# A change to a kernel

A Trainium2 kernel in Tile for eight cores. Each change is traced through the code before it is run; then its result is given, and at the end why.

## The inputs

From the reference program:

~~~python
D_MODEL = 2048
BATCH = 1
SEQ = 256
DEPTH = 2
CHUNK = 64
Q_BLOCK = 128
N_MIXERS = 2
N_ATTN_LAYERS = (DEPTH + 1) // 2
N_GDN_LAYERS = DEPTH // 2
RMS_EPS = 1e-6
DIFF_HEADS = D_MODEL // 256
DIFF_HEAD_DIM = 128
DIFF_QK_DIM = 2 * DIFF_HEADS * DIFF_HEAD_DIM
DIFF_V_DIM = DIFF_HEADS * 2 * DIFF_HEAD_DIM
LAMBDA_STD = 0.1
GDN_HEAD_DIM = 128
GDN_QK_HEADS = D_MODEL // 128
GDN_V_HEADS = 2 * GDN_QK_HEADS
GDN_REPEAT = GDN_V_HEADS // GDN_QK_HEADS
GDN_KEY_DIM = GDN_QK_HEADS * GDN_HEAD_DIM
GDN_VALUE_DIM = GDN_V_HEADS * GDN_HEAD_DIM
GDN_CONV = 4
GDN_IN_DIM = 2 * GDN_KEY_DIM + 2 * GDN_VALUE_DIM + 2 * GDN_V_HEADS
D_FF = ((8 * D_MODEL // 3 + 127) // 128) * 128
FFN_CONV = 3
kernel_name = 'hybrid_diffattn_gdn_convffn'
~~~

The reference program's inputs, by name, type and shape, before any split over the cores:

~~~text
x: bfloat16 [1, 256, 2048]
mixer_norm: bfloat16 [2, 2048]
ffn_norm: bfloat16 [2, 2048]
diff_w_qkv: bfloat16 [1, 2048, 6144]
diff_q_norm: bfloat16 [1, 128]
diff_k_norm: bfloat16 [1, 128]
diff_lambda_q1: bfloat16 [1, 128]
diff_lambda_k1: bfloat16 [1, 128]
diff_lambda_q2: bfloat16 [1, 128]
diff_lambda_k2: bfloat16 [1, 128]
diff_subln: bfloat16 [1, 256]
diff_w_o: bfloat16 [1, 2048, 2048]
gdn_w_in: bfloat16 [1, 2048, 12352]
gdn_conv_w: bfloat16 [1, 4, 8192]
gdn_A_log: bfloat16 [1, 32]
gdn_dt_bias: bfloat16 [1, 32]
gdn_norm: bfloat16 [1, 128]
gdn_w_out: bfloat16 [1, 4096, 2048]
ffn_w_up: bfloat16 [2, 2048, 11008]
ffn_conv_w: bfloat16 [2, 3, 11008]
ffn_conv_b: bfloat16 [2, 11008]
ffn_w_down: bfloat16 [2, 5504, 2048]
~~~

## The kernel

This version passes the check below. Parts that the changes do not touch are left out, as marked.

~~~python
import numpy as np
import ml_dtypes
from concourse import mybir
import concourse.bass as bass
A = mybir.AluOpType
F = mybir.ActivationFunctionType
BF = mybir.dt.bfloat16
FH = mybir.dt.float16
FP = mybir.dt.float32
X_ = mybir.AxisListType.X
AXES = ("core_a", "core_b", "hbm")
def input_shard_spec():
    return {
        "diff_w_o": (None, None, AXES),
        "ffn_w_down": (None, None, AXES),
        "gdn_w_out": (None, None, AXES),
        "ffn_norm": (None, AXES),
    }
def _consts():
    j = np.arange(128)[:, None]
    i = np.arange(128)[None, :]
    us = (j < i).astype(np.float32)
# ... lines 23 to 26 left out
    cb = np.concatenate([np.eye(128), us, -30000.0 * (j > i), m32, m32.T, o64.T, o128.T, np.tile(np.eye(32), (4, 1)), ui], axis=1).astype(ml_dtypes.bfloat16)
# ... lines 28 to 35 left out
def kernel(tc, ins, outs):
    nc = tc.nc
    V, S, T, P = nc.vector, nc.scalar, nc.tensor, nc.gpsimd
    GRP = [list(range(8))]
# ... lines 40 to 47 left out
    def nosync(a, b):
        tc.add_manual_dep(a.ins, b.ins.name,
                          mybir.DependencyInfo(mybir.DependencyClass.NoSync, mybir.DependencyReason.DATA), reason="order")
    def table(name):
        p = S.preload_act_table_set(name)
        for u in tab["users"]:
            nosync(p, u)
        tab["pre"], tab["users"] = p, []
    def tact(*a, **k):
        i = S.activation(*a, **k)
        nosync(i, tab["pre"])
        tab["users"].append(i)
        return i
    def wdma(o, i):
        d = nc.sync.dma_start(out=o, in_=i)
        if gate[0] is not None:
            tc.add_manual_dep(d.ins, gate[0].ins.name,
                              mybir.DependencyInfo(mybir.DependencyClass.Sync, mybir.DependencyReason.DATA),
                              reason="gate")
    with tc.sbuf_pool(name="sb", bufs=1) as pool, tc.psum_pool(name="pp", bufs=1) as pp:
        def sb(name, shape, dt=BF):
            return pool.tile(shape, dt, name=name)
        def bk(i, name, shape=(128, 512), dt=FP):
            return pp.tile(list(shape), dt, name=name, tag="b%d" % i, bufs=1)
# ... lines 72 to 74 left out
        WZ = sb("WZ", [128, 16, 512])
        UP = sb("UP", [128, 16, 1392])
        DN = sb("DN", [128, 6, 8, 256])
        BIG = sb("BIG", [128, 6, 8, 256])
        XTS = [sb("XT", [128, 2, 8, 256]), B1[:, 8192:12288].rearrange("p (a r c) -> p a r c", a=2, r=8)]
        XT = XTS[1]
# ... lines 81 to 96 left out
        wba = sb("wba", [128, 16, 8])
# ... lines 98 to 127 left out
        for n, nm in enumerate(("q1", "k1", "q2", "k2")):
# ... lines 129 to 145 left out
        UPALL = [(n, j, g) for j in range(2) for n, gs in (("A", (0, 1)), ("B", (0, 1)), ("R", (0,))) for g in gs]
        def load_up(l, parts=UPALL):
            d = ins["ffn_w_up"][l].rearrange("(r j p) c -> j p r c", p=128, j=2)
            u = UP[:].rearrange("p (r j) c -> j p r c", j=2)
            for n, j, g in parts:
                if n == "R":
                    wdma(u[j][:, :, 688:752], d[j][:, :, bass.ds(pid * 688 + 6128, 64)])
                    continue
                rs = slice(g * 4, g * 4 + 4)
                for c0, c1, o, dd in (((0, 384, 0, 0), (0, 384, 752, 5504)) if n == "A" else
                                      ((384, 688, 0, 0), (384, 640, 752, 5504))):
                    wdma(u[j][:, rs, o + c0:o + c1], d[j][:, rs, bass.ds(pid * 688 + dd + c0, c1 - c0)])
        def load_dn(l, pieces=(0, 1, 2, 3, 4, 5)):
            d = ins["ffn_w_down"][l].rearrange("(r q) c -> r q c", q=688)
            for t in pieces:
                if t == 5:
                    for r in range(8):
                        wdma(DN[r * 16:(r + 1) * 16, 5, 0:3, :], d[r, 640:688, :].rearrange("(c p) n -> p c n", p=16))
                    continue
                for rg in range(2):
                    rs = slice(rg * 4, rg * 4 + 4)
                    wdma(DN[:, t, rs, :], d[rs, t * 128:(t + 1) * 128, :].rearrange("r p c -> p r c"))
        win = ins["gdn_w_in"][0].rearrange("(k p) c -> p k c", p=128)
        def load_small(n):
            with nc.allow_non_contiguous_dma("gates"):
                if n == 0:
                    wdma(wba[:, :, 0:4], win[:, :, bass.ds(pid * 4 + 12288, 4)])
                    return
                wdma(wba[:, :, 4:8], win[:, :, bass.ds(pid * 4 + 12320, 4)])
                wdma(adt[:, 0, :], ins["gdn_A_log"][0:1, bass.ds(pid * 4, 4)].partition_broadcast(128))
                wdma(adt[:, 1, :], ins["gdn_dt_bias"][0:1, bass.ds(pid * 4, 4)].partition_broadcast(128))
# ... lines 177 to 184 left out
        V.tensor_copy(C0[:], ps[:, 0:16])
        def split(nm, v, shape):
            t = sb(nm, [128, 2] + shape)
            V.tensor_copy(t[:, 0], v)
            V.tensor_tensor(t[:, 1], v, t[:, 0], op=A.subtract)
            return t
# ... lines 191 to 195 left out
        def dsb(shape, dt=BF):
            n = int(np.prod(shape)) * (2 if dt == FP else 1)
            v = dnf[:, dno[0]:dno[0] + n]
            dno[0] += n
            if dt != BF:
                v = v.bitcast(dt)
            return v
# ... lines 203 to 237 left out
        def proj(n, ks):
            for k in ks:
                for t in range(2):
                    if n == 2:
                        l_, r_ = h0[:, k, t * 128:(t + 1) * 128], wqkv[:, k, 512:768]
                    else:
                        l_, r_ = wqkv[:, k, n * 256 + t * 128:n * 256 + (t + 1) * 128], h0[:, k, :]
                    T.matmul(pqkv[n][:, t * 256:(t + 1) * 256], l_, r_, start=(k == 0 and t == 0), stop=(k == 15),
                             skip_group_check=True)
# ... lines 247 to 297 left out
        QB = ((1, slice(128, 384)), (0, slice(0, 128)))
# ... lines 299 to 334 left out
        def warm(n):
            for _ in range(n):
                T.matmul(pwarm[:], identb, wqkv[:, 0, 0:512], start=True, stop=True)
        oT = sb("oT", [128, 2, 256])
        def block(outs_, n):
            c = tc.collective(replica_groups=GRP, shared_outs=outs_, sems=n)
            return c, c.__enter__()
        def xouts(z):
            return [XTS[z][:, 0], XTS[z][:, 1], stalls[z][:]]
        blk, cc = block([BIG[:, 0], BIG[:, 1]] + xouts(0), 5)
        if True:
# ... lines 346 to 362 left out
            for t in (1, 0):
                cc.wait_inc(cc.sems[1 - t], 16, acquire=[BIG[:, t]])
        table("silu_and_others")
        warm(5)
# ... lines 367 to 369 left out
        for n in range(7):
            lo = n * 128 if n < 5 else (624 if n == 5 else 560)
            w = 64 if n == 5 else 128
            T.transpose(pc[0:w, n * 16:(n + 1) * 16], V2[:, lo:lo + w], identb[0:16, 0:16])
        V.tensor_copy(C2[:, 0:5, :], pc[:, 0:80].rearrange("p (a b) -> p a b", b=16))
# ... lines 375 to 379 left out
        V.tensor_copy(C3[:], pc3[:, 0:32].rearrange("p (a b) -> p a b", b=4))
        wqk = B3[:].rearrange("p (k c) -> p k c", k=16)
        wv = B1[:, 0:8192].rearrange("p (k c) -> p k c", k=16)
        wout = B2[:].rearrange("p (k c) -> p k c", k=32)
        wout_d = ins["gdn_w_out"][0].rearrange("(k p) c -> p k c", p=128)
        def load_qk(n):
            for kg in range(4):
                ks = slice(kg * 4, kg * 4 + 4)
                wdma(wqk[:, ks, n * 256:(n + 1) * 256], win[:, ks, bass.ds(pid * 256 + n * 2048, 256)])
        def load_v(kgs=(0, 1, 2, 3)):
            for kg in kgs:
                ks = slice(kg * 4, kg * 4 + 4)
                wdma(wv[:, ks, :], win[:, ks, bass.ds(pid * 512 + 4096, 512)])
        def load_z():
            for kg in range(4):
                ks = slice(kg * 4, kg * 4 + 4)
                wdma(WZ[:, ks, :], win[:, ks, bass.ds(pid * 512 + 8192, 512)])
        def load_wout():
            for kg in range(4):
                wdma(wout[:, kg * 8:kg * 8 + 8, :], wout_d[:, kg * 8:kg * 8 + 8, :])
        def hook_a(i):
            gate[0] = i
            load_up(0, UPALL[5:])
        def hook_up0(i):
            gate[0] = i
            load_dn(0)
        def hook_b(i):
            gate[0] = i
            load_qk(1)
        def hook_q(i):
            gate[0] = i
            load_qk(0)
            wdma(cb[:, 128:1056], cbd[:, 128:1056])
            stq.append(i)
        stq = []
        xo = sb("xo", [128, 2, 256], FP)
        xg = sb("xg", [128, 2, 256])
        xog = sb("xog", [128, 2, 256], FP)
        sq = sb("sq", [128, 2, 256])
        st = sb("st", [128, 2], FP)
        stsum = sb("stsum", [128, 2], FP)
        rT = sb("rT", [128, 2], FP)
        rB = sb("rB", [128, 256], FP)
        def mix_down(cc, sems, z, nm, ktiles, gcol, first, early_a=None, early_b=None, hook=None, hook_at=0, hook2=None, hook3=None):
            pms = [bk(6 + m, "pd%s%d" % (nm, m), (128, 256)) for m in range(2)]
            seen = [0, 0]
            tot = [sum(1 for q in ktiles if q[0] == m) for m in range(2)]
            XT, stall = XTS[z], stalls[z]
            if True:
                if first:
                    for m in range(2):
                        for t in range(2):
                            T.matmul(pms[m][:, t * 128:(t + 1) * 128], xown[:, t, m * 128:(m + 1) * 128], identb,
                                     start=(t == 0), stop=False, skip_group_check=True)
                def flush(m):
                    pm = pms[m]
                    if first:
                        i_ = V.tensor_scalar(xg[:, m, :], pm[:], gcol[m], None, op0=A.mult)
                        if hook2 and m == 1:
                            hook2(i_)
                    else:
                        V.scalar_tensor_tensor(xg[:, m, :], pm[:], gcol[m], xog[:, m, :], op0=A.mult, op1=A.add)
                    cc.remote_dma_broadcast_einops(XT[:, m], xg[:, m, :], remote_sem=sems[m], repeat="R p f -> S p R f")
                    if first:
                        S.activation(xo[:, m, :], pm[:], F.Copy)
                    else:
                        V.tensor_tensor(xo[:, m, :], pm[:], xo[:, m, :], op=A.add)
                    S.activation(sq[:, m, :], xo[:, m, :], F.Square)
                for (m, w, a, ts_) in ktiles:
                    i_ = T.matmul(pms[m][:, ts_], w[:, m * 128:(m + 1) * 128], a, start=(seen[m] == 0 and not first),
                             stop=(seen[m] == tot[m] - 1), skip_group_check=True)
                    if hook and m == 0 and seen[m] == hook_at:
                        hook(i_)
                    seen[m] += 1
                    if seen[m] == tot[m]:
                        flush(m)
                cc.wait_inc(sems[0], 16, acquire=[XT[:, 0]])
                if early_a:
                    early_a()
                pst = bk(6, "pst" + nm)
                for m in range(2):
                    for t in range(2):
                        T.matmul(pst[:, t:t + 1], sq[:, m, t * 128:(t + 1) * 128], onesb[:, 0:1],
                                 start=(m == 0 and t == 0), stop=(m == 1 and t == 1), skip_group_check=True)
                i_ = V.tensor_copy(st[:], pst[:, 0:2])
                if hook3:
                    hook3(i_)
                cc.remote_dma_broadcast_einops(stall[:], st[:], remote_sem=sems[2], repeat="R p f -> S p R f")
                if early_b:
                    early_b()
                cc.wait_inc(sems[1], 16, acquire=[XT[:, 1]])
                cc.wait_inc(sems[2], 16, acquire=[stall[:]])
        def next_xog(gcol):
            for m in range(2):
                S.activation(xog[:, m, :], xo[:, m, :], F.Copy, scale=gcol[m])
        def rstd_tok(z, hook=None):
            i_ = V.tensor_reduce(stsum[:], stalls[z][:].rearrange("p r t -> p t r"), X_, A.add)
            if hook:
                hook(i_)
            V.tensor_scalar(stsum[:], stsum[:], 1.0 / 2048, 1e-6, op0=A.mult, op1=A.add)
            return P.tensor_tensor(rT[:], stsum[:], nhalf[:, 0:2], op=A.pow)
        def rstd_row(nm):
            pr = bk(7, "pr" + nm)
            for t in range(2):
                i_ = T.matmul(pr[:, t * 128:(t + 1) * 128], rT[:, t:t + 1].broadcast_to([128, 128]), identf,
                         start=(t == 0), stop=(t == 1), skip_group_check=True)
            S.activation(rB[:], pr[:, 0:256], F.Copy)
            return i_
# ... lines 488 to 494 left out
        class Up:
            def __init__(self, l, nm):
                self.l, self.nm = l, nm
                self.banks = None
            def run(self, t, j):
# ... lines 500 to 504 left out
                for r in range(8):
                    k = r * 2 + j
                    for s in range(2 if t < 5 else 1):
                        lh = UP[:, k, s * 752 + t * 128: s * 752 + (t + 1) * 128] if t < 5 else UP[:, k, 624:752]
                        i_ = T.matmul(bank[:, s * 256:(s + 1) * 256], lh, XTS[0][:, j, r, :],
                                      start=(j == 0 and r == 0 and s == 0), stop=(j == 1 and r == 7),
                                      skip_group_check=True)
            def early_a(self):
                self.run(0, 0)
            def early_b(self):
                for t in range(1, 6):
                    self.run(t, 0)
            def finish(self, cc, hook=None, hook2=None):
                if True:
                    for t in range(6):
# ... lines 520 to 527 left out
                        if t >= 2:
                            cc.wait_inc(cc.sems[t - 2], 16, acquire=[BIG[:, t - 2]])
                    cc.wait_inc(cc.sems[4], 16, acquire=[BIG[:, 4]])
                    cc.wait_inc(cc.sems[5], 16, acquire=[BIG[:, 5, 0:3]])
            def evac(self, t, z, cc):
                l, bank = self.l, self.banks[t]
                u, a2, a1, a0 = ub[:, z], tb[:, z], tc1[:, z], tc0[:, z]
                if t < 5:
# ... lines 536 to 549 left out
                    V.tensor_tensor(act[:, t, :], sil[:, z, :], a2[:, 0], op=A.mult)
                    cc.remote_dma_broadcast_einops(BIG[:, t], act[:, t, :], remote_sem=cc.sems[t], repeat="R p f -> S p R f")
                else:
                    V.tensor_tensor(u[:, 0, 2:258], bank[:, 0:256], rB[:], op=A.mult)
                    for s in (1, 0):
                        p_ = slice(s * 64, s * 64 + 64)
                        col = lambda i: C2[p_, 5 + s, s * 8 + i:s * 8 + i + 1]
                        S.activation(a2[p_, 0], u[p_, 0, 2:258], F.Identity, scale=col(l * 3 + 2), bias=col(6 + l))
                        V.tensor_scalar(a1[p_, 0], u[p_, 0, 1:257], col(l * 3 + 1), None, op0=A.mult)
# ... lines 559 to 562 left out
                    i_ = V.tensor_tensor(act[0:64, t, :], sil[0:64, z, :], a2[0:64, 0], op=A.mult)
                    cc.remote_dma_broadcast_einops(BIG[:, t, 0:3], act[16:64, t, :], remote_sem=cc.sems[t],
                                                   repeat="R (c p) f -> S (R p) c f", sizes={"p": 16})
                    return i_
        def dn_tiles():
            return [(DN[:, t, r, :], BIG[:, t, r, :]) for t in range(6) for r in range(8 if t < 5 else 3)]
        def dn_order():
            a = [(0, n) for n in range(24)] + [(1, n) for n in range(8)] + [(0, n) for n in range(24, 32)]
            a += [(1, n) for n in range(8, 12)] + [(0, n) for n in range(32, 43)]
            return a + [(1, n) for n in range(12, 43)]
        ALL = slice(0, 256)
        acts = [BIG[:, t] if t < 5 else BIG[:, t, 0:3] for t in range(6)]
        def dn_seq():
            ts_ = dn_tiles()
            return [(m, ts_[n][0], ts_[n][1], ALL) for m, n in dn_order()]
        g1 = [C1[:, 12:13], C1[:, 13:14]]
        g2 = [C1[:, 10:11], C1[:, 11:12]]
        up0 = Up(0, "f0")
        mix_down(cc, cc.sems[2:5], 0, "a", [(m, wo[:, r * 2 + j, :], BIG[:, t, r, j * 128:(j + 1) * 128], slice(t * 128, (t + 1) * 128))
                       for m in range(2) for t in (1, 0) for j in range(2) for r in range(8)],
                 [C1[:, 8:9], C1[:, 9:10]], True, up0.early_a, up0.early_b, hook2=hook_a)
        blk.__exit__(None, None, None)
        blk, cc = block(acts + xouts(1), 9)
        up0.finish(cc, hook_up0, hook_b)
        next_xog(g1)
        korder = [r * 2 + j for j in range(2) for r in range(8)]
        XT2 = XTS[1]
        xk = lambda k: XT2[:, k % 2, k // 2, :]
        pair = {}
        def pairmm(nm, w, c0, todo):
            if nm not in pair:
                pair[nm] = bk({"k": 0, "q": 1, "v0": 4, "v1": 5}[nm], "pp" + nm)
            pm = pair[nm]
            for j, r, s_ in todo:
                T.matmul(pm[:, s_ * 256:(s_ + 1) * 256], w[:, r * 2 + j, c0 + s_ * 128:c0 + (s_ + 1) * 128],
                         XT2[:, j, r, :], start=(j == 0 and r == 0 and s_ == 0), stop=(j == 1 and r == 7),
                         skip_group_check=True)
        jrs = lambda js: [(j, r, s_) for j in js for r in range(8) for s_ in range(2)]
        mix_down(cc, cc.sems[6:9], 1, "b", dn_seq(), g1, False, lambda: pairmm("k", wqk, 256, jrs([0])), hook3=hook_q)
        blk.__exit__(None, None, None)
        table("natural_log_exp_and_others")
        bgf = BIG[:].rearrange("p a r c -> p (a r c)")
        m8 = lambda v: v.rearrange("p (m c) -> p m c", m=8)
        N_, NT, XF0, XF1, NO64, NO128, DTF = [m8(bgf[:, i * 1024:(i + 1) * 1024]) for i in range(7)]
        D64 = m8(bgf[:, 7168:7680])
        E64 = m8(bgf[:, 7680:8192])
        TT = m8(bgf[:, 8192:9216])
        Xc0, Xc1, XTc, Sc, Ec, STc, Fc, FTc = [m8(bgf[:, 9216 + i * 256:9472 + i * 256]) for i in range(8)]
        og = bgf[:, 9216:10240].rearrange("p (t h c) -> p t h c", t=2, h=4)
        ogT = bgf[:, 10240:11264].rearrange("p (t c) -> p t c", t=2)
        sgf = bgf[:, 11264:12288].bitcast(FP)
        b3o = [0]
        def gsb(*shape):
            n = int(np.prod(shape))
            v = dnf[:, b3o[0]:b3o[0] + n]
            b3o[0] += n
            if len(shape) == 2:
                return v.rearrange("p (a b) -> p a b", a=shape[0])
            return v.rearrange("p (a b c) -> p a b c", a=shape[0], b=shape[1])
        gu0 = sb("gu", [128, 2, 260], FH)
        gu1 = tb[:].rearrange("p a b c -> p (a b c)")[:, 0:520].rearrange("p (s c) -> p s c", s=2)
# ... lines 624 to 632 left out
        QK = gsb(2, 384)
        KD = gsb(4, 128)
        QD = gsb(4, 384)
# ... lines 636 to 639 left out
        DW = DN[:, 0:2].rearrange("p a r c -> p (a r c)").bitcast(FH).rearrange("p (n t c) -> p n t c", n=8, t=4)
        def diags(ns, eng):
            for n in ns:
                for tap in range(4):
                    i_ = eng.tensor_scalar(DW[:, n, tap, :], identh[:], C3[:, n, tap:tap + 1], None, op0=A.mult)
                    if eng is P:
                        tc.add_manual_dep(i_.ins, stq[0].ins.name,
                                          mybir.DependencyInfo(mybir.DependencyClass.Sync, mybir.DependencyReason.DATA),
                                          reason="after the exchange")
        diags((2, 3), V)
        diags((0, 1), P)
        for v_ in (XF0, XF1, TT, D64, DTF):
            V.memset(v_, 0.0)
        def hook_g(i):
            gate[0] = i
            load_v()
            load_z()
            load_wout()
            load_up(1)
        hook_g(V.tensor_reduce(stsum[:], stalls[1][:].rearrange("p r t -> p t r"), X_, A.add))
        lT = sb("lT", [128, 2], FP)
        tact(lT[:], stsum[:], F.Ln, scale=1.0 / 2048, bias=epst[:])
        tact(rT[:], lT[:], F.Exp, scale=-0.5)
        pairmm("k", wqk, 256, [(1, r, s_) for s_ in range(2) for r in range(8)])
        prg = bk(7, "prg")
        for t in range(2):
            T.matmul(prg[:, t * 128:(t + 1) * 128], stsum[:, t:t + 1].broadcast_to([128, 128]), identf,
                     start=(t == 0), stop=(t == 1), skip_group_check=True)
        pg = bk(2, "pg")
        for n, k in enumerate(korder):
            for t in range(2):
                T.matmul(pg[:, t * 8:(t + 1) * 8], xk(k)[:, t * 128:(t + 1) * 128], wba[:, k, :],
                         start=(n == 0 and t == 0), stop=(n == 15), skip_group_check=True)
        tact(rB[:], prg[:, 0:256], F.Ln, scale=1.0 / 2048, bias=epst[:])
        tact(rB[:], rB[:], F.Exp, scale=-0.5)
        cvp = bk(3, "cvk")
        def conv_mm(pc_, n, g, s_):
            for tap in range(4):
                T.matmul(pc_[:, s_ * 256:(s_ + 1) * 256], DW[:, n + s_, tap, :], g[:, s_, tap:tap + 256],
                         start=(s_ == 0 and tap == 0), stop=(tap == 3), skip_group_check=True)
        def evac(pm, g, s_):
            V.tensor_tensor(g[:, s_, 3:259], pm[:, s_ * 256:(s_ + 1) * 256], rB[:], op=A.mult)
        for s_ in range(2):
            evac(pair["k"], gu0, s_)
        gy = sb("gy", [128, 2, 8], FP)
        for t in range(2):
            V.tensor_scalar(gy[:, t, :], pg[:, t * 8:(t + 1) * 8], rT[:, t:t + 1], None, op0=A.mult)
        V.tensor_tensor(gy[:, :, 4:8], gy[:, :, 4:8], adt[:, 1:2, :].broadcast_to([128, 2, 4]), op=A.add)
        ge = sb("ge", [128, 2, 8], FP)
        V.tensor_scalar(ge[:, :, 0:4], gy[:, :, 0:4], -80.0, None, op0=A.max)
        V.scalar_tensor_tensor(ge[:, :, 4:8], gy[:, :, 4:8], -1.0, gy[:, :, 4:8], op0=A.mult, op1=A.max)
        ea = sb("ea", [128, 4], FP)
        tact(ge[:], ge[:], F.Exp, scale=-1.0)
        tact(ge[:], ge[:], F.Ln, bias=one1[:])
# ... lines 694 to 699 left out
        fills = []
        def fill(n=None, upto=None):
            while fills and (n is None or n > 0):
                f, c, tag = fills.pop(0)
                f()
                if n is not None:
                    n -= c
                if upto is not None and tag == upto:
                    break
        def later(f, c=1, tag=None):
            fills.append((f, c, tag))
        vq = [[(lambda p=p, q_=q_: pairmm("v%d" % p, wv, 256 * p, [q_])) for q_ in jrs([0, 1])] for p in range(2)]
        for q_ in jrs([0, 1]):
            later(lambda q_=q_: pairmm("q", wqk, 0, [q_]))
        for f in vq[0][:20]:
            later(f)
        fill(8)
        for s_ in range(2):
            conv_mm(cvp, 2, gu0, s_)
        fill(4)
        gsq = sil
        ls = sb("ls", [128, 2, 4], FP)
# ... lines 722 to 724 left out
        for s_ in range(2):
# ... lines 726 to 738 left out
        for p in range(2):
            T.matmul(pG[:, 8:12], ones1, gh[:, p, 0, :], start=False, stop=(p == 1), skip_group_check=True)
        nG = sb("nG", [128, 4, 2], FP)
        V.scalar_tensor_tensor(nG[:].rearrange("p h t -> p t h"), pG[:, 0:8].rearrange("p (t h) -> p t h", t=2), -1.0,
# ... lines 743 to 747 left out
        for hq in range(2):
            pb = bk(4 + hq, "pGb%d" % hq)
            pbs.append(pb)
            for b in range(4):
                h, t = 2 * hq + b // 2, b % 2
                for p in range(2):
                    T.matmul(pb[:, b * 128:(b + 1) * 128], gh[:, p, t, h:h + 1].broadcast_to([128, 128]), utri,
                             start=(b == 0 and p == 0), stop=False, skip_group_check=True)
            pb4 = pb[:].rearrange("p (b c) -> p b c", b=4)
            T.matmul(pb4, identb, negm.unsqueeze(1).broadcast_to([128, 4, 128]), start=False, stop=False, skip_group_check=True)
            for p in range(2):
                T.matmul(pb4, identb, nGh[:, p, hq * 4:hq * 4 + 4].unsqueeze(2).broadcast_to([128, 4, 128]),
                         start=False, stop=(p == 1), skip_group_check=True)
            tact(Dm[:, 2 * hq:2 * hq + 2].rearrange("p h t c -> p (h t c)"), pb[:], F.Exp)
            V.tensor_tensor(DmS[:, 2 * hq:2 * hq + 2].rearrange("p h t c -> p (h t) c"),
# ... lines 763 to 766 left out
        for hq in range(2):
            pk = bk(6 + hq, "pkk%d" % hq)
            T.matmul(pk[:, 0:256], qk[:, 2 + hq, 0:128], qk[:, 2 + hq, :], start=True, stop=True)
            T.matmul(pk[:, 256:384], qk[:, 2 + hq, 128:256], qk[:, 2 + hq, 128:256], start=True, stop=True)
            KKb.append(pk)
        for hq in range(2):
            pk = KKb[hq]
            for t in range(2):
                T.matmul(pls[:, hq * 2 + t:hq * 2 + t + 1], gsq[:, hq, t * 128:(t + 1) * 128], onesb[:, 0:1],
                         start=(hq == 0 and t == 0), stop=(t == 1), skip_group_check=True)
            if hq == 0:
                fill(6)
            V.tensor_scalar(ls[:, :, 2 + hq], pls[:, hq * 2:hq * 2 + 2], 1e-6, None, op0=A.add)
            V.reciprocal(rk2[:, :, hq], ls[:, :, 2 + hq])
            for t, c0 in ((0, 0), (1, 256)):
                V.scalar_tensor_tensor(N_[:, t * 4 + 2 * hq:t * 4 + 2 * hq + 2, :],
                                       pk[:, c0:c0 + 128].unsqueeze(1).broadcast_to([128, 2, 128]), rk2[:, t, hq:hq + 1],
                                       DmS[:, 2 * hq:2 * hq + 2, t, :], op0=A.mult, op1=A.mult)
        pGc = bk(0, "pGc")
        for h in range(4):
            for p in range(2):
                T.matmul(pGc[:, h * 128:(h + 1) * 128], gh[:, p, 1, h:h + 1].broadcast_to([128, 128]), utri,
                         start=(h == 0 and p == 0), stop=(p == 1), skip_group_check=True)
        for h in range(4):
            tact(Dc[:, h, :], pGc[:, h * 128:(h + 1) * 128], F.Exp, bias=nGc[:, h:h + 1])
        fill(28)
        V.tensor_scalar(nrk2[:], rk2[:, 0, :], -1.0, None, op0=A.mult)
        ri = sb("ri", [128, 2, 2], FP)
        lr = sb("lr", [128, 2, 2], FP)
        cs = [0]
        quads = [slice(32 * b, 32 * b + 32) for b in range(4)]
        def chain_ps(dt=FP, n=512):
            cs[0] += 1
            return bk((3, 6, 7)[cs[0] % 3], "ch%d" % cs[0], (128, n), dt)
        def prod(lhs, rhs, w=32):
            p = chain_ps()
            for m in range(8):
                T.matmul(p[:, m * w:(m + 1) * w], lhs[:, m, :], rhs[:, m, :], start=True, stop=True)
            return p[:, 0:8 * w].rearrange("p (m c) -> p m c", m=8)
        def expand(dst, src):
            for b, q_ in enumerate(quads):
                if b == 3:
                    S.activation(dst[q_, :, q_], src[q_], F.Copy)
                else:
                    V.tensor_copy(dst[q_, :, q_], src[q_])
        for q_ in quads:
            V.tensor_scalar(Xc0[q_], N_[q_, :, q_], -1.0, None, op0=A.mult)
        V.transpose(XTc.rearrange("p m c -> p (m c)"), Xc0.rearrange("p m c -> p (m c)"))
        expand(XF0, XTc)
# ... lines 816 to 825 left out
        def conv_later(pc_, n, g, done):
            for s_ in range(2):
                for tap in range(4):
                    def f(s_=s_, tap=tap):
                        T.matmul(pc_[:, s_ * 256:(s_ + 1) * 256], DW[:, n + s_, tap, :], g[:, s_, tap:tap + 256],
                                 start=(s_ == 0 and tap == 0), stop=(tap == 3), skip_group_check=True)
                        if s_ == 1 and tap == 3:
                            done()
                    later(f)
        def q_done():
            tact(qk[:, 0:2, :], cvq[:].rearrange("p (a b) -> p a b", a=2), F.Silu)
            V.tensor_tensor(gsq[:], qk[:, 0:2, :], qk[:, 0:2, :], op=A.mult)
        def pqk(hq):
            pk = bk((1, 0)[hq], "pqk%d" % hq)
            T.matmul(pk[:, 0:256], qk[:, 2 + hq, 0:128], qk[:, hq, :], start=True, stop=True)
            T.matmul(pk[:, 256:384], qk[:, 2 + hq, 128:256], qk[:, hq, 128:256], start=True, stop=True)
            S.activation(QK[:, hq, 0:256], pk[:, 0:256], F.Copy, scale=rk2[:, 0, hq:hq + 1])
            V.tensor_scalar(QK[:, hq, 256:384], pk[:, 256:384], rk2[:, 1, hq:hq + 1], None, op0=A.mult)
            for o, d in ((0, Dm[:, 2 * hq:2 * hq + 2, 0, :]), (128, Dc[:, 2 * hq:2 * hq + 2, :]), (256, Dm[:, 2 * hq:2 * hq + 2, 1, :])):
                (P if o == 128 else V).tensor_tensor(QD[:, hq * 2:hq * 2 + 2, o:o + 128],
                                                     QK[:, hq:hq + 1, o:o + 128].broadcast_to([128, 2, 128]), d, op=A.mult)
        def q_stat():
            pl = bk(2, "plsq")
            for s_ in range(2):
                for t in range(2):
                    T.matmul(pl[:, t * 2 + s_:t * 2 + s_ + 1], gsq[:, s_, t * 128:(t + 1) * 128], onesb[:, 0:1],
                             start=(s_ == 0 and t == 0), stop=(s_ == 1 and t == 1), skip_group_check=True)
            V.tensor_scalar(ls[:, :, 0:2], pl[:, 0:4].rearrange("p (a b) -> p a b", b=2), 1e-6, None, op0=A.add)
            P.tensor_tensor(lr[:], ls[:, :, 0:2], nhalf[:, 0:4].rearrange("p (a b) -> p a b", a=2), op=A.pow)
        def ev2(nm, g):
            def f():
                for s_ in range(2):
                    evac(pair[nm], g, s_)
            return f
        def v_done(p, cv):
            def f():
                tact(vv[:, 2 * p:2 * p + 2, :], cv[0][:].rearrange("p (a b) -> p a b", a=2), F.Silu)
            return f
        def v_tr(p):
            pt = bk(4 + p, "ptv%d" % p, (128, 512), BF)
            for s_ in range(2):
                for t in range(2):
                    T.transpose(pt[:, (t * 2 + s_) * 128:(t * 2 + s_ + 1) * 128], vv[:, 2 * p + s_, t * 128:(t + 1) * 128], identb)
            for t in range(2):
                V.tensor_scalar(vs[:, t, 2 * p:2 * p + 2, :], pt[:, t * 256:(t + 1) * 256].rearrange("p (a b) -> p a b", a=2),
                                ri[:, t, p:p + 1], None, op0=A.mult)
        cvv = [[None], [None]]
        def mk(p, b):
            def f():
                cvv[p][0] = bk(b, "cvv%d" % p)
            return f
        later(ev2("q", gu1), 0)
        conv_later(cvq, 0, gu1, q_done)
        for f in vq[0][20:]:
            later(f)
        later(ev2("v0", gu0), 0)
        later(lambda: pqk(0), 2)
        later(q_stat, 1)
        later(lambda: pqk(1), 2)
        for f in vq[1][:12]:
            later(f)
        class Lazy:
            def __init__(self, b, nm):
                self.b, self.nm, self.t = b, nm, None
            def __getitem__(self, k):
                if self.t is None:
                    self.t = bk(self.b, self.nm)
                return self.t[k]
        cva, cvb = Lazy(2, "cvv0"), Lazy(1, "cvv1")
        conv_later(cva, 4, gu0, v_done(0, [cva]))
        for f in vq[1][12:]:
            later(f)
        later(ev2("v1", gu1), 0)
        later(lambda: v_tr(0), 2)
        ZP = [(t, c, c + 256) for t in range(2) for c in (0, 256)]
        zb = [Lazy(0, "pz0"), Lazy(2, "pz1"), Lazy(7, "pz2"), Lazy(0, "pz3")]
        def zmm(i, n):
            t, c0, c1 = ZP[i]
            k = korder[n]
            T.matmul(zb[i][:, 0:c1 - c0], xk(k)[:, t * 128:(t + 1) * 128], WZ[:, k, c0:c1], start=(n == 0), stop=(n == 15))
            if n == 15:
                tact(zz[:, t, c0:c1], zb[i][:, 0:c1 - c0], F.Silu, scale=rT[:, t:t + 1])
        zu = [(lambda n=n, i=i: zmm(i, n), 1, "z%d" % i if n == 15 else None) for i in range(4) for n in range(16)]
        for u in zu[:10]:
            later(*u)
        conv_later(cvb, 6, gu1, v_done(1, [cvb]))
        for u in zu[10:18]:
            later(*u)
        later(lambda: v_tr(1), 2, "vs")
        for u in zu[18:]:
            later(*u)
        xc, xf = [Xc0, Xc1], [XF0, XF1]
        G_ = 13
        pS = None
        for r in range(4):
            a, b = r % 2, 1 - r % 2
            pX = prod(xf[a], xc[a])
            if r > 0:
                pS = prod(xf[a], Sc)
            S.activation(xc[b], pX, F.Copy)
            V.transpose(XTc.rearrange("p m c -> p (m c)"), xc[b].rearrange("p m c -> p (m c)"))
            expand(xf[b], XTc)
            if r > 0:
                V.tensor_tensor(Sc, Sc, pS, op=A.add)
            if r == 0:
                fill(8)
                pnt = bk(5, "pnt", (128, 1024), BF)
                for m in range(8):
                    T.transpose(pnt[:, m * 128:(m + 1) * 128], N_[:, m, :], identb)
                S.activation(NT, pnt[:].rearrange("p (m c) -> p m c", m=8), F.Copy)
                fill(8)
            else:
                fill(G_)
            if r == 1:
                V.tensor_tensor(NO64, NT, o64t.unsqueeze(1).broadcast_to([128, 8, 128]), op=A.mult)
                V.tensor_tensor(NO128, NT, o128t.unsqueeze(1).broadcast_to([128, 8, 128]), op=A.mult)
        pS = prod(xf[0], Sc)
        V.tensor_tensor(Sc, Sc, pS, op=A.add)
        fill(10)
        pE = prod(NO64, Sc)
        S.activation(Ec, pE, F.Copy)
        V.transpose(STc.rearrange("p m c -> p (m c)"), Sc.rearrange("p m c -> p (m c)"))
        expand(DTF, STc)
        fill(9)
        pF = prod(DTF, Ec)
        S.activation(Fc, pF, F.Copy, scale=-1.0)
        for b, q_ in enumerate(quads):
            c_ = slice(0, 32) if b % 2 == 0 else slice(32, 64)
            if b % 2 == 0:
                P.tensor_copy(D64[q_, :, c_], Sc[q_])
                V.tensor_copy(D64[q_, :, 32:64], Fc[q_])
            else:
                V.tensor_copy(D64[q_, :, c_], Sc[q_])
        V.transpose(FTc.rearrange("p m c -> p (m c)"), Fc.rearrange("p m c -> p (m c)"))
        V.tensor_copy(DTF[32:64, :, 0:32], FTc[0:32])
        V.tensor_copy(DTF[96:128, :, 64:96], FTc[64:96])
        fill(10)
        pE = prod(NO128, D64, 64)
        S.activation(E64, pE, F.Copy)
        V.tensor_copy(TT[0:64, :, 0:64], D64[0:64])
        V.tensor_copy(TT[64:128, :, 64:128], D64[64:128])
        fill(9)
        pF = prod(DTF, E64, 64)
        V.tensor_scalar(TT[0:64, 0:4, 64:128], pF[0:64, 0:4], -1.0, None, op0=A.mult)
        S.activation(TT[0:64, 4:8, 64:128], pF[0:64, 4:8], F.Copy, scale=-1.0)
        hs = lambda p, h: p[:, h * 128:(h + 1) * 128]
        if any(t_ == "vs" for _, _, t_ in fills):
            fill(None, "vs")
        pw1 = bk(6, "pw1")
        pw = bk(3, "pw0")
        for h in range(4):
            T.matmul(hs(pw, h), TT[:, h, :], vs[:, 0, h, :], start=True, stop=True)
        for h in range(4):
            T.matmul(hs(pw1, h), identb, vs[:, 1, h, :], start=(h == 0), stop=False, skip_group_check=True)
        def cp2(dst, pw):
            V.tensor_copy(dst[:, 0:2, :], pw[:, 0:256].rearrange("p (m c) -> p m c", m=2))
            S.activation(dst[:, 2:4, :], pw[:, 256:512].rearrange("p (m c) -> p m c", m=2), F.Copy)
        cp2(uu[:, 0], pw)
        fill(4)
        for h in range(4):
            T.matmul(hs(pw1, h), KD[:, h, :], uu[:, 0, h, :], start=False, stop=True, skip_group_check=True)
        cp2(r1, pw1)
        po_ = [bk(4, "po0"), bk(1, "po1")]
        for h in range(4):
            T.matmul(hs(po_[0], h), QD[:, h, 0:128], uu[:, 0, h, :], start=True, stop=True)
        for h in range(4):
            T.matmul(hs(po_[1], h), QD[:, h, 128:256], uu[:, 0, h, :], start=(h == 0), stop=False, skip_group_check=True)
        fill(4)
        pw2 = bk(7, "pw2")
        for h in range(4):
# ... lines 996 to 999 left out
        of = sb("of", [128, 2, 4], FP)
# ... lines 1001 to 1006 left out
        def out_norm(t):
            for h in range(4):
                S.activation(junk[:, 0:128], hs(po_[t], h), F.Square, accum_out=so[:, t, h:h + 1])
            V.tensor_tensor(of[:, t, :], q3[:, t, :], so[:, t, :], op=A.mult)
            V.tensor_scalar(of[:, t, :], of[:, t, :], 1e-6, None, op0=A.add)
            P.tensor_tensor(of[:, t, :], of[:, t, :], nhalf[:, 0:4], op=A.pow)
            V.tensor_tensor(of[:, t, :], of[:, t, :], q2[:, t, :], op=A.mult)
            V.tensor_tensor(dg[:, t], identb.unsqueeze(1).broadcast_to([128, 4, 128]),
                            of[:, t, :].unsqueeze(2).broadcast_to([128, 4, 128]), op=A.mult)
        BG = BIG[:].rearrange("p a r c -> p (a r c)")[:, 0:8192].rearrange("p (t r f) -> p t r f", t=2, r=8)
        out_norm(0)
        fill(4)
        for h in range(4):
            T.matmul(hs(po_[1], h), QD[:, h, 256:384], uu[:, 1, h, :], start=False, stop=True, skip_group_check=True)
        out_norm(1)
        blk, cc = block([BG[:, t, :, c0:c1] for t, c0, c1 in ZP] + xouts(0), 7)
        def out_gate(i):
            t, c0, c1 = ZP[i]
            h0_, h1_ = c0 // 128, c1 // 128
            V.tensor_tensor(og[:, t, h0_:h1_], po_[t][:, c0:c1].rearrange("p (h c) -> p h c", c=128),
                            zz[:, t, c0:c1].rearrange("p (h c) -> p h c", c=128), op=A.mult)
        def out_send(i):
            t, c0, c1 = ZP[i]
            pt = bk((3, 5, 6, 3)[i], "ptog%d" % i)
            for h in range(c0 // 128, c1 // 128):
                T.matmul(hs(pt, h), og[:, t, h, :], dg[:, t, h, :], start=True, stop=True)
            cm = (c0 + c1) // 2
            V.tensor_scalar(ogT[:, t, c0:cm], pt[:, c0:cm], C1[:, 14:15], None, op0=A.mult)
            S.activation(ogT[:, t, cm:c1], pt[:, cm:c1], F.Copy, scale=C1[:, 14:15])
            cc.remote_dma_broadcast_einops(BG[:, t, :, c0:c1], ogT[:, t, c0:c1], remote_sem=cc.sems[i], repeat="R p f -> S p R f")
        def need(tag):
            if any(t_ == tag for _, _, t_ in fills):
                fill(None, tag)
        for i in range(4):
            need("z%d" % i)
            out_gate(i)
            fill(10)
            out_send(i)
        for i, (t, c0, c1) in enumerate(ZP):
            cc.wait_inc(cc.sems[i], 16, acquire=[BG[:, t, :, c0:c1]])
        up1 = Up(1, "f1")
        next_xog(g2)
        mix_down(cc, cc.sems[4:7], 0, "c", [(m, wout[:, r * 4 + h, :], BG[:, t, r, h * 128:(h + 1) * 128], slice(t * 128, (t + 1) * 128))
                       for m in range(2) for t, c0, c1 in ZP for r in range(8) for h in range(c0 // 128, c1 // 128)],
                 g2, False, up1.early_a, up1.early_b)
        def hook_up1(i):
            gate[0] = i
            load_dn(1)
        blk.__exit__(None, None, None)
        blk, cc = block(acts + [XT[:, 0], XT[:, 1, :, 0:128], XT[:, 1, :, 128:256]], 9)
        up1.finish(cc, hook_up1)
        yo = sb("yo", [128, 2, 256])
        tiles = dn_tiles()
        nt = len(tiles)
        py = [(bk(6, "py0", (128, 256)), 0, 0, 256), (bk(7, "py1", (128, 128)), 1, 0, 128), (bk(0, "py2", (128, 128)), 1, 128, 256)]
        for p, t, c0, c1 in py:
            for m in range(c0 // 128, c1 // 128):
                T.matmul(p[:, m * 128 - c0:(m + 1) * 128 - c0], xo[:, m, t * 128:(t + 1) * 128], identf,
                         start=(m * 128 == c0), stop=False, skip_group_check=True)
        def ymm(n, i):
            p, t, c0, c1 = py[n]
            w, a = tiles[i]
            T.matmul(p[:], a[:, t * 128:(t + 1) * 128], w[:, c0:c1], start=False, stop=(i == nt - 1), skip_group_check=True)
            if i == nt - 1:
                V.tensor_copy(yo[:, t, c0:c1], p[:])
                cc.remote_dma_broadcast_einops(XT[:, t, :, c0:c1], yo[:, t, c0:c1], remote_sem=cc.sems[6 + n],
                                               repeat="R p f -> S p R f")
        order = dn_order()
        cut = order.index((0, nt - 1)) + 1
        for t, i in order[:cut]:
            ymm(0, i) if t == 0 else (ymm(1, i), ymm(2, i))
        for n in (1, 2):
            for t, i in order[cut:]:
                ymm(n, i)
        for n, (p, t, c0, c1) in enumerate(py):
            cc.wait_inc(cc.sems[6 + n], 16, acquire=[XT[:, t, :, c0:c1]])
        blk.__exit__(None, None, None)
        for t in range(2):
# ... lines 1085 to 1087 left out
~~~

## The check

Each version is built for the chip and then run in the instruction-level simulator with its race detector on. The run must end, and the outputs must be finite and agree with the reference within bounds. A version can fail by a data race, a semaphore race, a deadlock, NaN or inf, wrong values, a read of memory that it has not written, or a refusal by the build. The simulator fills memory that was never written with NaN and refuses most reads of bytes that still belong to an earlier tile. Tile gives a tile its slot at its first write; tiles of one tag take their slots in the order in which the code first writes them, while other ready work may be reordered; a deadlock over slots is found when the kernel is built.

## Change 1, to the kernel above

~~~diff
--- before.py
+++ after.py
@@ -420,10 +420,9 @@
         stsum = sb("stsum", [128, 2], FP)
         rT = sb("rT", [128, 2], FP)
         rB = sb("rB", [128, 256], FP)
-        def mix_down(cc, sems, z, nm, ktiles, gcol, first, early_a=None, early_b=None, hook=None, hook_at=0, hook2=None, hook3=None):
-            pms = [bk(6 + m, "pd%s%d" % (nm, m), (128, 256)) for m in range(2)]
-            seen = [0, 0]
-            tot = [sum(1 for q in ktiles if q[0] == m) for m in range(2)]
+        def mix_down(cc, sems, z, nm, ktiles, gcol, first, early_a=None, early_b=None, hook=None, hook_at=0, hook2=None, hook3=None, pre=None):
+            pms, seen = pre or ([bk(6 + m, "pd%s%d" % (nm, m), (128, 256)) for m in range(2)], [0, 0])
+            tot = [seen[m] + sum(1 for q in ktiles if q[0] == m) for m in range(2)]
             XT, stall = XTS[z], stalls[z]
             if True:
                 if first:
@@ -598,7 +597,16 @@
                          XT2[:, j, r, :], start=(j == 0 and r == 0 and s_ == 0), stop=(j == 1 and r == 7),
                          skip_group_check=True)
         jrs = lambda js: [(j, r, s_) for j in js for r in range(8) for s_ in range(2)]
-        mix_down(cc, cc.sems[6:9], 1, "b", dn_seq(), g1, False, lambda: pairmm("k", wqk, 256, jrs([0])), hook3=hook_q)
+        pgl = []
+        def gates_mm(j):
+            if j == 0:
+                pgl.append(bk(2, "pg"))
+            for r in range(8):
+                for t in range(2):
+                    T.matmul(pgl[0][:, t * 8:(t + 1) * 8], XT2[:, j, r, t * 128:(t + 1) * 128], wba[:, r * 2 + j, :],
+                             start=(j == 0 and r == 0 and t == 0), stop=(j == 1 and r == 7), skip_group_check=True)
+        mix_down(cc, cc.sems[6:9], 1, "b", dn_seq(), g1, False, lambda: pairmm("k", wqk, 256, jrs([0])), lambda: gates_mm(0),
+                 hook3=hook_q)
         blk.__exit__(None, None, None)
         table("natural_log_exp_and_others")
         bgf = BIG[:].rearrange("p a r c -> p (a r c)")
@@ -660,16 +668,15 @@
         lT = sb("lT", [128, 2], FP)
         tact(lT[:], stsum[:], F.Ln, scale=1.0 / 2048, bias=epst[:])
         tact(rT[:], lT[:], F.Exp, scale=-0.5)
-        pairmm("k", wqk, 256, [(1, r, s_) for s_ in range(2) for r in range(8)])
+        kq = [(1, r, s_) for s_ in range(2) for r in range(8)]
+        pairmm("k", wqk, 256, kq[:6])
         prg = bk(7, "prg")
         for t in range(2):
             T.matmul(prg[:, t * 128:(t + 1) * 128], stsum[:, t:t + 1].broadcast_to([128, 128]), identf,
                      start=(t == 0), stop=(t == 1), skip_group_check=True)
-        pg = bk(2, "pg")
-        for n, k in enumerate(korder):
-            for t in range(2):
-                T.matmul(pg[:, t * 8:(t + 1) * 8], xk(k)[:, t * 128:(t + 1) * 128], wba[:, k, :],
-                         start=(n == 0 and t == 0), stop=(n == 15), skip_group_check=True)
+        pairmm("k", wqk, 256, kq[6:])
+        gates_mm(1)
+        pg = pgl[0]
         tact(rB[:], prg[:, 0:256], F.Ln, scale=1.0 / 2048, bias=epst[:])
         tact(rB[:], rB[:], F.Exp, scale=-0.5)
         cvp = bk(3, "cvk")
@@ -789,7 +796,7 @@
                          start=(h == 0 and p == 0), stop=(p == 1), skip_group_check=True)
         for h in range(4):
             tact(Dc[:, h, :], pGc[:, h * 128:(h + 1) * 128], F.Exp, bias=nGc[:, h:h + 1])
-        fill(28)
+        fill(33)
         V.tensor_scalar(nrk2[:], rk2[:, 0, :], -1.0, None, op0=A.mult)
         ri = sb("ri", [128, 2, 2], FP)
         lr = sb("lr", [128, 2, 2], FP)
@@ -898,7 +905,7 @@
         later(ev2("v1", gu1), 0)
         later(lambda: v_tr(0), 2)
         ZP = [(t, c, c + 256) for t in range(2) for c in (0, 256)]
-        zb = [Lazy(0, "pz0"), Lazy(2, "pz1"), Lazy(7, "pz2"), Lazy(0, "pz3")]
+        zb = [Lazy(0, "pz0"), Lazy(2, "pz1"), Lazy(5, "pz2"), Lazy(0, "pz3")]
         def zmm(i, n):
             t, c0, c1 = ZP[i]
             k = korder[n]
@@ -915,7 +922,6 @@
         for u in zu[18:]:
             later(*u)
         xc, xf = [Xc0, Xc1], [XF0, XF1]
-        G_ = 13
         pS = None
         for r in range(4):
             a, b = r % 2, 1 - r % 2
@@ -935,7 +941,7 @@
                 S.activation(NT, pnt[:].rearrange("p (m c) -> p m c", m=8), F.Copy)
                 fill(8)
             else:
-                fill(G_)
+                fill({1: 16, 2: 21, 3: 14}[r])
             if r == 1:
                 V.tensor_tensor(NO64, NT, o64t.unsqueeze(1).broadcast_to([128, 8, 128]), op=A.mult)
                 V.tensor_tensor(NO128, NT, o128t.unsqueeze(1).broadcast_to([128, 8, 128]), op=A.mult)
@@ -1027,7 +1033,7 @@
                             zz[:, t, c0:c1].rearrange("p (h c) -> p h c", c=128), op=A.mult)
         def out_send(i):
             t, c0, c1 = ZP[i]
-            pt = bk((3, 5, 6, 3)[i], "ptog%d" % i)
+            pt = bk((3, 2, 3, 2)[i], "ptog%d" % i)
             for h in range(c0 // 128, c1 // 128):
                 T.matmul(hs(pt, h), og[:, t, h, :], dg[:, t, h, :], start=True, stop=True)
             cm = (c0 + c1) // 2
@@ -1037,18 +1043,37 @@
         def need(tag):
             if any(t_ == tag for _, _, t_ in fills):
                 fill(None, tag)
+        wo_pre = []
+        def wout_tiles(m, i):
+            t, c0, c1 = ZP[i]
+            return [(m, wout[:, r * 4 + h, :], BG[:, t, r, h * 128:(h + 1) * 128], slice(t * 128, (t + 1) * 128))
+                    for r in range(8) for h in range(c0 // 128, c1 // 128)]
+        def wout_mm(m, i):
+            if not wo_pre:
+                wo_pre.append(([bk(6 + m_, "pdc%d" % m_, (128, 256)) for m_ in range(2)], [0, 0]))
+            pms, seen = wo_pre[0]
+            for m_, w, a, ts_ in wout_tiles(m, i):
+                T.matmul(pms[m][:, ts_], w[:, m * 128:(m + 1) * 128], a, start=(seen[m] == 0), stop=False, skip_group_check=True)
+                seen[m] += 1
+        def arrived(i):
+            t, c0, c1 = ZP[i]
+            cc.wait_inc(cc.sems[i], 16, acquire=[BG[:, t, :, c0:c1]])
         for i in range(4):
             need("z%d" % i)
             out_gate(i)
-            fill(10)
+            if i == 3:
+                fill()
+                arrived(0)
+                wout_mm(0, 0)
+            else:
+                fill(10)
             out_send(i)
-        for i, (t, c0, c1) in enumerate(ZP):
-            cc.wait_inc(cc.sems[i], 16, acquire=[BG[:, t, :, c0:c1]])
+        for i in range(1, 4):
+            arrived(i)
         up1 = Up(1, "f1")
         next_xog(g2)
-        mix_down(cc, cc.sems[4:7], 0, "c", [(m, wout[:, r * 4 + h, :], BG[:, t, r, h * 128:(h + 1) * 128], slice(t * 128, (t + 1) * 128))
-                       for m in range(2) for t, c0, c1 in ZP for r in range(8) for h in range(c0 // 128, c1 // 128)],
-                 g2, False, up1.early_a, up1.early_b)
+        mix_down(cc, cc.sems[4:7], 0, "c", [q_ for m, i in [(0, 1), (0, 2), (1, 0), (1, 1), (0, 3), (1, 2), (1, 3)] for q_ in wout_tiles(m, i)],
+                 g2, False, up1.early_a, up1.early_b, pre=wo_pre[0])
         def hook_up1(i):
             gate[0] = i
             load_dn(1)
~~~

### Trace

1. Hunks, in order.
 - mix_down gains `pre`: accumulators `pms` and counters `seen` may come from outside, and `tot` adds `seen`. Banks 6 and 7.
 - `gates_mm(j)`: tile "pg" in bank 2, first written in the `early_b` of mixer "b"; reads `XT2[:, j]` and `wba`.
 - The "k" products are split 6 + 10 around `prg` (bank 7); `gates_mm(1)` replaces the old pg loop.
 - `fill(28)` becomes `fill(33)`; `G_` goes, and the per-round fills become 16, 21, 14.
 - pz2 moves from bank 7 to bank 5.
 - ptog0..3 move from banks 3, 5, 6, 3 to banks 3, 2, 3, 2.
 - `wout_mm(0, 0)` runs after `arrived(0)`, ahead of the last send; mixer "c" gets a reordered tile list and `pre=wo_pre[0]`.

2. mix_down with `pre`. `pre or (...)` short-circuits on a non-empty tuple, so "pdc0" and "pdc1" are made once. For "a" and "b" `pre` is None, `seen=[0,0]`, and `tot` is as before. For "c", `wout_tiles(0,0)` gives 8 × 2 = 16 tiles, so `seen=[16,0]`. The list holds (0,1), (0,2), (0,3) = 48 for m=0, so tot[0] = 64; m=1 has 4 × 16 = 64. Stop and `flush(0)` fall on the last tile of (0,3), `flush(1)` on the last of (1,3). Every (m, i) pair occurs exactly once.

3. Are the accumulate flags still right? In `wout_mm` only the first matmul has `start=(seen[m] == 0)`. The Trainium skill's PSUM page says that a first matmul clears the bits of the whole bank on the quadrants written, and that later ones overwrite where the bit is clear. Columns 128:256 (t=1) are first written by (0,2) with start false, find clear bits and overwrite. In mix_down seen[0] is 16, so no second start destroys the 16 partial sums. For m=1 the start comes on (1,0) in bank 7, a different bank. The flags hold.

4. `gates_mm(0)` in `early_b`. It reads `XT2[:, 0]`; `cc.wait_inc(sems[0], 16, acquire=[XT[:, 0]])` stands before `early_a`, hence before it. `gates_mm(1)` reads `XT2[:, 1]`, after the acquire of `XT[:, 1]` that ends mix_down. The k index `r * 2 + j` over j then r equals `korder`, and start and stop fall at the same first and last trips. Does anything take bank 2 between the new first write and the old place? The printed tiles there are prg (7) and pair k (0), so no. The six up0 banks are evacuated in `finish`, ahead of mixer "b"; their numbers are in left-out lines.

5. Who writes `wba` before the earlier read? `load_small(0)` and `load_small(1)`, whose calls are left out. No call stands in the printed code between mixer "b" and the old pg loop; lines 624 to 632 and 636 to 639 are unseen. This remains a small open point.

6. The split of k: `kq[:6]` is (1, 0..5, s 0), the rest is r 6, 7 for s 0 and all of s 1. Start is only for j=0, and stop for r=7 of each half. `prg` in bank 7 cannot clear bank 0. `stsum` is written by the reduce in `hook_g`, earlier. `pg = pgl[0]` precedes its reader `gy`.

7. `fill(33)`. The list then holds 32 q products and 20 of v0, 52 in all. Printed fills of 8, 4 and 6 make 18, and 33 brings 51. Should unseen fills bring more, `while fills` just ends. Could a Silu run before its table? Only pairmm items are in the list then; the Silu items are appended later. v0 (bank 4) begins at item 33, after pGb0 is read by the exp; that crossing lay inside the old `fill(28)` too, at 18 + 15.

8. The rounds, with one item left over. r=0: 8 units (1 + 7 conv), then pnt in bank 5, then 8 (1 conv, 7 of v0). r=1, 16 units: 5 of v0, pqk0 (2), q_stat (1), pqk1 (2), 6 of v1. r=2, 21: 6 of v1, 8 conv, 7 of v1. r=3, 14: 13 of v1, then v_tr(0), whose cost of 2 overshoots by one. Does v1 (bank 5) start before pnt is read? It starts in r=1, after the NT copy in r=0. Even a few units of shift from unseen fills keep v1 behind pnt, because 12 + 5 + 8 units or so lie before it.

9. After the rounds: fill(10) is z 0..9; fill(9) is 8 conv and z 10; fill(10) is z 11..17, v_tr(1) and z 18; fill(9) is z 19..27. If "vs" is still listed, `fill(None, "vs")` drains it before pw1. So ptv0 (4) and cvv1 (1) are issued and read before po0 (4) and po1 (1).

10. pz2 in bank 5. Its predecessor is ptv1, read by the two `tensor_scalar` of `v_tr(1)`, an item ahead of `zu[18:]`; pz2 starts at z index 32. The old next user of bank 5, ptog1, is gone. Next is Up1, after `tact(zz...)`. The order in the queue closes it.

11. ptog1 in bank 2: predecessor pz1. `need("z1")` stands before `out_gate(1)`, so pz1's matmuls and Silu are in code before ptog1's first write. ptog3 follows ptog1's evacuation in the same bank, and ptog2 follows ptog0 in bank 3. pw0 in bank 3 was read by `cp2(uu[:, 0], pw)`. There is no cycle in bank 2 or 3.

12. pdc0 in bank 6, written while sends go on: would ptog2 have sat there? It moved to 3, so pw1, read by `cp2(r1, pw1)`, is the predecessor. pdc1 in bank 7 follows pw2; pz2 no longer uses 7. Lines 996 to 999 are left out, with pw2's remaining work. `pst` in bank 6 comes after flush(0) has read pdc0.

13. `arrived(0)` before `out_send(3)`: can it deadlock across cores? It needs every core's send 0, which stands three sends earlier in code and needs nothing from wait 0. Send 3 waits at most for PE work that itself depends only on peers' send 0. The four semaphores are distinct, and each is waited once: 0, then `range(1, 4)`. The interleaving resembles `finish`, where waits follow later sends.

14. Race on BIG: `wout_mm(0,0)` reads `BG[:, 0, r, 0:256]`, acquired by `arrived(0)`. Send 3 lands in `BG[:, 1, :, 256:512]`, elements 4096 and up, disjoint. og and ogT sit from 9216. Block entry is unmoved, so earlier readers of BIG are covered as before. `fill()` at i=3 finds nothing, because z3 is the last item.

15. Remaining names: `G_` has no other printed use, `xk` and `korder` still serve zmm, and no new SBUF tile appears. `next_xog(g2)` stays ahead of the flush that reads `xog`.

16. Weighing. No fault is found. The riskiest new access is the early accumulation into bank 6 across two call sites, closed by the shared `seen` with `start=(seen[m] == 0 and not first)`. Next is the early read of received data, closed by `arrived(0)`. The unseen `load_small` calls and pw2 lines leave some doubt. The forecast is a pass.

Verdict before the run: it passes the check (chance of passing: 87 in 100).

### Result

The version passed the check.

## Why change 1 passed

A near version deadlocked:

~~~text
concourse.bass_interp.DeadlockException: Deadlock detected!
Tile pw2_1750 (needed by I-1751, InstMatmult from kernel.py::1002) is waiting for a slot of tag 'b7' of pool 'pp' (bufs=1); all of that tag's slots are held by pz2_1745.
If the tiles on a line above must be live at the same time, raise bufs= for their tag or give some of them another tag.
Core 0, ins I-1752, InstMatmult from kernel.py::1002 deadlocked waiting for instruction I-1751, InstMatmult from kernel.py::1002 to start in instruction I-1752
Core 0, ins I-1753, InstMatmult from kernel.py::1002 deadlocked waiting for instruction I-1752, InstMatmult from kernel.py::1002 to start in instruction I-1753
[cut]
~~~

From that version to this one:

~~~diff
--- before.py
+++ after.py
@@ -906,5 +906,5 @@
         later(lambda: v_tr(0), 2)
         ZP = [(t, c, c + 256) for t in range(2) for c in (0, 256)]
-        zb = [Lazy(0, "pz0"), Lazy(2, "pz1"), Lazy(7, "pz2"), Lazy(0, "pz3")]
+        zb = [Lazy(0, "pz0"), Lazy(2, "pz1"), Lazy(5, "pz2"), Lazy(0, "pz3")]
         def zmm(i, n):
             t, c0, c1 = ZP[i]
@@ -1034,5 +1034,5 @@
         def out_send(i):
             t, c0, c1 = ZP[i]
-            pt = bk((3, 5, 3, 5)[i], "ptog%d" % i)
+            pt = bk((3, 2, 3, 2)[i], "ptog%d" % i)
             for h in range(c0 // 128, c1 // 128):
                 T.matmul(hs(pt, h), og[:, t, h, :], dg[:, t, h, :], start=True, stop=True)
~~~

The easiest place to break was the slot of "pz2", whose 16 matmuls are spread over several fills.

Counting printed fills, the larger `fill(33)` and `{1: 16, 2: 21, 3: 14}` bring the queue to z27 before `pw1`. The two `fill(4)` calls before `pw2 = bk(7, "pw2")` then issue z28..31 and z32..35. So "pz2" takes its slot with four of its 16 matmuls, and the rest are later in code.

In the near version both tiles had tag b7. The message says `pw2_1750` waits for tag 'b7' "held by pz2_1745". The matmuls and the Silu that would release "pz2" come after the "pw2" matmuls in code, and the tag has one slot. The rule comes from the message (bufs=1, all slots held, each later matmul waiting for the one before it to start) and the code order.

`Lazy(5, "pz2")` keeps it right. Bank 5's earlier tile "ptv1" is read inside `v_tr(1)`, queued ahead of `zu[18:]`. With `(3, 2, 3, 2)[i]` no send tile uses bank 5.

The first kernel also had "pz2" in bank 7. Its `fill(28)` and `G_ = 13` put only z0..25 before "pw2" by the printed fills, so "pz2" began later. Keeping `(3, 5, 3, 5)` with "pz2" in bank 5 was not run.

On a chip. No chip run of this version is shown, and a pass in the simulator leaves that open.

The trace in hindsight. The forecast was right. Steps 9 and 10 decided it: the recount gives z19..27 in the last fill before "pw1", "pz2" from z32, and "ptv1" read before that. Step 12's "pz2 no longer uses 7" is the line the near run proves necessary, though no step says that "pz2" would straddle "pw2". Steps 5, 4 and 12 left doubts on the `load_small` calls, the up0 banks and the lines around "pw2"; the pass settles these for the simulator. Step 7's total rests on fills that may be in left-out lines.

To carry over. When fill counts ahead of an in-order matmul stream change, recount which queued item stands at each fixed tile, and check that no lazily made tile of the same one-slot tag is begun before that tile and finished after it.
